# A change to a kernel

A Trainium2 kernel in raw Bass for eight cores. Each change is traced through the code before it is run; then its result is given, and at the end why.

## The inputs

From the reference program:

~~~python
D_MODEL = 1024
BATCH = 16
SEQ = 2048
DEPTH = 2
D_FF = ((8 * D_MODEL // 3 + 255) // 256) * 256
D_CONV = D_MODEL // 2
CONV_WIDTH = 31
D_SHORT = D_MODEL // 4
SHORT_WIDTH = 3
D_POOL = D_MODEL // 4
POOL_WINDOWS = (2, 4, 8, 16)
POOL_GROUPS = len(POOL_WINDOWS)
POOL_GROUP_DIM = D_POOL // POOL_GROUPS
N_BRANCH = 3
IN_COLS = 2 * D_CONV + 3 * D_SHORT + D_POOL + N_BRANCH * D_MODEL
EPS = 1e-6
_SPLITS = list(np.cumsum([D_CONV, D_CONV, D_SHORT, D_SHORT, D_SHORT, D_POOL]).tolist())
def setup_inputs(seed: int = 0) -> dict:
    key = jax.random.key(seed)
    ks = jax.random.split(key, 24)
    def dense(k, shape):
        return jax.random.normal(k, shape, jnp.float32) * (shape[-2] ** -0.5)
    def gain(k, shape, s=0.05):
        return 1.0 + s * jax.random.normal(k, shape, jnp.float32)
    def small(k, shape, s=0.02):
        return s * jax.random.normal(k, shape, jnp.float32)
    return {
        "x": jax.random.normal(ks[0], (BATCH, SEQ, D_MODEL), jnp.float32),
        "norm_ffn1_g": gain(ks[1], (DEPTH, D_MODEL)),
        "ffn1_w_gate": dense(ks[2], (DEPTH, D_MODEL, D_FF)),
        "ffn1_w_up": dense(ks[3], (DEPTH, D_MODEL, D_FF)),
        "ffn1_w_down": dense(ks[4], (DEPTH, D_FF, D_MODEL)),
        "norm_mix_g": gain(ks[5], (DEPTH, D_MODEL)),
        "w_in": dense(ks[6], (DEPTH, D_MODEL, IN_COLS)),
        "conv_dw": jax.random.normal(ks[7], (DEPTH, CONV_WIDTH, D_CONV), jnp.float32) * (CONV_WIDTH ** -0.5),
        "conv_b": small(ks[8], (DEPTH, D_CONV)),
        "conv_ln_g": gain(ks[9], (DEPTH, D_CONV)),
        "conv_ln_b": small(ks[10], (DEPTH, D_CONV)),
        "w_pa": dense(ks[11], (DEPTH, D_CONV, D_MODEL)),
        "short_dw": jax.random.normal(ks[12], (DEPTH, SHORT_WIDTH, D_SHORT), jnp.float32) * (SHORT_WIDTH ** -0.5),
        "w_pb": dense(ks[13], (DEPTH, D_SHORT, D_MODEL)),
        "pool_w": dense(ks[14], (DEPTH, POOL_GROUPS, POOL_GROUP_DIM, POOL_GROUP_DIM)),
        "pool_scale": gain(ks[15], (DEPTH, D_POOL), 0.1),
        "w_pc": dense(ks[16], (DEPTH, D_POOL, D_MODEL)),
        "w_o": dense(ks[17], (DEPTH, D_MODEL, D_MODEL)),
        "norm_ffn2_g": gain(ks[18], (DEPTH, D_MODEL)),
        "ffn2_w_gate": dense(ks[19], (DEPTH, D_MODEL, D_FF)),
        "ffn2_w_up": dense(ks[20], (DEPTH, D_MODEL, D_FF)),
        "ffn2_w_down": dense(ks[21], (DEPTH, D_FF, D_MODEL)),
        "final_norm_g": gain(ks[22], (D_MODEL,)),
    }
~~~

## The kernel

This version passes the check below. Parts that the changes do not touch are left out, as marked.

~~~python
import numpy as np
from contextlib import ExitStack
import concourse.bass as bass
import concourse.mybir as mybir
from concourse.bass_utils import run_bass_kernel_spmd
F32 = mybir.dt.float32
F32R = mybir.dt.float32r
BF16 = mybir.dt.bfloat16
ALU = mybir.AluOpType
AF = mybir.ActivationFunctionType
D_MODEL = 1024
BATCH = 16
SEQ = 2048
DEPTH = 2
D_FF = 2816
FC = D_FF // 128
KC = D_MODEL // 128
EPS = 1e-6
N_CORES = 8
TT = 512
NT = 2
T = TT * NT
HALVES = SEQ // T
FFN_GROUPS = [list(range(0, 11)), list(range(11, 22))]
NS = 8
UCOLS = 2048
CW = 31
HA = CW - 1
HU = 16
HB = 2
PL = 168
NP = DEPTH * PL + 8
P_N1, P_NM, P_N2, P_CW, P_CB, P_LG, P_LB, P_SW, P_PS = 0, 8, 16, 24, 148, 152, 156, 160, 166
NCONST = 32
W_IN_ORDER = [14, 15, 4, 0, 5, 1, 6, 2, 7, 3, 10, 12, 8, 11, 13, 9]
def _kxn_block(w, cidx):
    k = w.shape[0] // 128
    blk = w[:, cidx * 128:(cidx + 1) * 128].reshape(k, 128, 128)
    return np.ascontiguousarray(blk.transpose(1, 0, 2)).reshape(128, k * 128)
# ... lines 40 to 43 left out
        which = stage[4]
# ... lines 45 to 54 left out
def unit_rows(depth):
    rows = {}
    for l in range(depth):
        for stage in (("F", 0, 0, l, 1), ("M1", 0, 0, l), ("M2", 0, 0, l), ("F", 0, 0, l, 2)):
            for u in stage_units(stage):
                rows[u] = len(rows)
    return rows
def unit_cols(u):
    return len(u[3]) * 128 if u[0] == "wd" else UCOLS
# ... lines 64 to 97 left out
def build_poolw(inp, depth):
    pw = np.zeros((128, depth, 256), np.float32)
    for l in range(depth):
        for g in range(4):
            c, gg = g // 2, g % 2
            pw[gg * 64:(gg + 1) * 64, l, c * 128 + gg * 64:c * 128 + (gg + 1) * 64] = inp["pool_w"][l][g]
    return pw
def build_params(inp, depth):
    p = np.zeros((128, NP), np.float32)
    def pc(v):
        return np.ascontiguousarray(np.asarray(v, np.float32).reshape(-1, 128).T)
# ... lines 109 to 123 left out
def build_consts():
    c = np.zeros((128, NCONST), np.float32)
    wins = {(0, 0): 2, (0, 1): 4, (1, 0): 8, (1, 1): 16}
    for ch in range(2):
        for hf in range(2):
            w = wins[(ch, hf)]
            for t in range(16):
                c[hf * 64:(hf + 1) * 64, ch * 16 + t] = 1.0 / min(t + 1, w)
    return c
F, M1, M2 = "F", "M1", "M2"
STAGES = [
# ... lines 135 to 142 left out
]
N_ACT = 2 * len(FFN_GROUPS[0])
N_FIRST = 6
N_SLOT = 2 * (N_ACT + NT * KC)
CONV_OPS = 4 * CW
CONV_PRE = 8
def norm_after(stage):
    kind, s, hf, l = stage[:4]
    if kind == M2:
        return ("f2", s, hf, l)
    if stage[4] == 1:
        return ("mx", s, hf, l)
    return ("f1", s, hf, l + 1) if l + 1 < DEPTH else ("fin", s, hf, l)
def norm_of(stage):
    return ("f%d" % stage[4],) + stage[1:4]
def fresh(i):
    nxt = STAGES[i + 1] if i + 1 < len(STAGES) else None
    return norm_of(nxt) if nxt and nxt[0] == F and nxt[3:] == (0, 1) else None
def carried(i):
    if not i:
        return norm_of(STAGES[0])
    return fresh(i - 1) if STAGES[i - 1][0] == M1 else norm_after(STAGES[i - 1])
def carry_at(i):
    return 1 if i else 3
def gate_steps(i, g):
    n = len(FFN_GROUPS[g])
    nfb = N_FIRST if g == 0 and carried(i) == norm_of(STAGES[i]) else 0
    return ([(f, tt) for tt in range(NT) for f in range(nfb)]
            + [(f, tt) for f in range(nfb, n) for tt in range(NT)])
class Behind:
    def __init__(self, m):
        first, last = STAGES.index((M1,) + m), STAGES.index((M2,) + m)
        self.m = m
        self.stages = [i for i in range(first, last) if STAGES[i][0] == F]
        self.slots = N_SLOT * len(self.stages)
        end = self.slots - 1 if len(self.stages) == 1 else 116
        weight = []
        for i in self.stages:
            first = [2.7] * N_ACT
            if carried(i) is not None:
                first[2:4] = [0.0, 0.0]
            weight += first + [1.65] * (NT * KC) + [2.7] * N_ACT
            weight += [1.65] * (KC + 3) + [0.0] * 4 + [1.65]
        total = sum(weight[:end + 1])
        self.cum, t = [], 0.0
        for w in weight:
            t += w
            self.cum.append(min(CONV_OPS, CONV_PRE + round((CONV_OPS - CONV_PRE) * t / total)))
        self.done = [min(n for n in range(self.slots) if self.cum[n] >= (j + 1) * CW) for j in range(4)]
    def slot(self, i, n):
        return self.stages.index(i) * N_SLOT + n
    def conv(self, n):
        return range(self.cum[n - 1] if n else CONV_PRE, self.cum[n])
    def sums(self, n):
        return [j for j in range(1, 4) if self.done[j] + 1 == n]
    def step(self, n):
        return n - self.done[3] - 1
    def inside(self, step):
        return self.done[3] + 1 + step < self.slots
MIXERS = [st[1:4] for st in STAGES if st[0] == M1]
BEHIND = {m: Behind(m) for m in MIXERS}
def behind(i):
    for m in MIXERS:
        if i in BEHIND[m].stages:
            return BEHIND[m]
    return None
LN_SUM, LN_MM, LN_STAT, LN_RSTD, LN_A0, LN_S0, LN_A1, LN_S1 = 0, 3, 4, 5, 7, 8, 8, 9
class Count:
    def __init__(self, sem, known, step=1):
        self.sem, self.known, self.step = sem, known, step
        self.n, self.seen = 0, {}
    def mark(self, *key):
        self.n += self.step
        assert key not in self.seen, key
        self.seen[key] = self.n
        return self.step
    def at(self, *key):
        return self.known[key] if self.known else 1
class Ring:
    def __init__(self, size, known):
        self.size, self.known, self.turn, self.seen = size, known, [], {}
    def take(self, place, name, *key):
        n = len(self.turn)
        self.turn.append((name, key))
        self.seen[place] = n % self.size
        return n % self.size, (self.turn[n - self.size] if n >= self.size else None)
    def of(self, *place):
        return self.known[place] if self.known else 0
SEMS = ("gate up wd stat win lnmm poolmm tgmm ymm wo "
        "sq silu ln rs aga cg u lnsq lnl lnr aact pp tg "
        "const h act xup halo aa cb sbb u_halo s p r conv lnm lnq lnv lnsub lnap ysum tgs mg fin "
        "acc lns lnvs "
        "params consts poolw x0 x1 xs0 xs1").split()
DMA_SEMS = ("params", "consts", "poolw", "x0", "x1", "xs0", "xs1")
def build_program(depth, known=None):
    known = known or {}
    nc = bass.Bass("TRN2", target_bir_lowering=False)
    rows = unit_rows(depth)
    units = [(i, u) for i, st in enumerate(STAGES) for u in stage_units(st)]
    n_tiles = 2 * HALVES
    xT = nc.dram_tensor("xT", [n_tiles, 128, KC, T], F32, kind="ExternalInput").ap()
    wstream = nc.dram_tensor("wstream", [len(rows), 128, UCOLS], F32, kind="ExternalInput").ap()
    poolw_d = nc.dram_tensor("poolw", [128, depth, 256], F32, kind="ExternalInput").ap()
    params_d = nc.dram_tensor("params", [128, NP], F32, kind="ExternalInput").ap()
    consts_d = nc.dram_tensor("consts", [128, NCONST], F32, kind="ExternalInput").ap()
    yT = nc.dram_tensor("yT", [n_tiles, 128, KC, T], F32, kind="ExternalOutput").ap()
    xs_d = nc.dram_tensor("xs", [2, 128, KC, T], F32, kind="Internal").ap()
    es = ExitStack()
    with es:
        def sb(name, shape, dt):
            return es.enter_context(nc.sbuf_tensor(name, shape, dt))
        x = sb("x", [128, KC, T], F32)
        hs = [sb("h%d" % s, [128, KC, T], BF16) for s in range(2)]
        ring = sb("ring", [128, NS, UCOLS], BF16)
        sc = sb("sc", [128, 4, TT], F32)
        acc = sb("acc", [128, TT], F32)
# ... lines 259 to 261 left out
        lnv = sb("lnv", [128, NT, TT], F32)
        params = sb("params_sb", [128, NP], F32)
        consts = sb("consts_sb", [128, NCONST], F32)
        poolw = sb("poolw_sb", [128, depth, 256], BF16)
        cb2 = sb("cb2", [128, depth, 4], F32)
        ones = sb("ones", [128, 128], F32)
        epsc = sb("epsc", [128, 2], F32)
        a_flat = sb("a", [128, 4 * (T + HA)], F32)
        co_v = sb("co", [128, 4, T], F32)
        R3 = sb("R3", [128, 7168], F32)
        a_act = sb("a_act", [128, 4, T], BF16)
        sbb = sb("sbb", [128, 2, T], BF16)
        pp = sb("pp", [128, 2, T], BF16)
        halo_a = sb("halo_a", [128, 2, depth, 4, HA], F32)
        halo_cb = sb("halo_cb", [128, 2, depth, 2, HB], F32)
        halo_u = sb("halo_u", [128, 2, depth, 2, HU], F32)
        ps = es.enter_context(nc.psum_tensor("ps", [128, 8, TT], F32))
        act_v = R3[:, 0:5632].bitcast(BF16).rearrange("p (f t) -> p f t", f=11)
        a_v = a_flat[:, :].rearrange("p (c t) -> p c t", c=4)
        tgs = [v[:, 0:3 * 2 * TT].rearrange("p (i r t) -> p i r t", i=3, r=2) for v in (R3, a_flat)]
        mg_v = R3[:, 3072:7168].bitcast(BF16).rearrange("p (c t) -> p c t", c=KC)
        cb_v = R3[:, 0:2 * (T + HB)].rearrange("p (c t) -> p c t", c=2)
        s_v = R3[:, 2056:2056 + 2 * TT].rearrange("p (r t) -> p r t", r=2)
        r1_v = R3[:, 0:T + HU]
        r2_v = R3[:, 1040:1040 + T + HU]
        u_v = R3[:, 3080:3080 + 2 * (T + HU)].rearrange("p (c t) -> p c t", c=2)
        p_v = R3[:, 5160:5160 + T].bitcast(BF16).rearrange("p (c t) -> p c t", c=2)
        c16_v = R3[:, 6184:6200]
        corr_v = consts[:, 0:32].rearrange("p (c t) -> p c t", c=2)
        cnt = {nm: Count(es.enter_context(nc.semaphore("s_" + nm)), known.get(nm), 16 if nm in DMA_SEMS else 1)
               for nm in SEMS}
        slot_sem = [es.enter_context(nc.semaphore("s_ring%d" % i)) for i in range(NS)]
        banks = Ring(8, known.get("banks"))
        scr = Ring(4, known.get("scr"))
        accrs = Ring(3, known.get("accrs"))
        used = [None] * len(units)
        used_known = known.get("used")
        def tsl(tt):
            return slice(tt * TT, (tt + 1) * TT)
        def col(c):
            return params[:, c:c + 1]
        def tensor_program(e):
            unit = [0]
            seen_h = set()
            def next_unit(i, kind):
                n = unit[0]
                unit[0] = n + 1
                assert units[n][0] == i and units[n][1][0] == kind, (units[n], i, kind)
                return n
            def loaded(n):
                if used[n] is None:
                    e.wait_ge(slot_sem[n % NS], 16 * (n // NS + 1))
                    used[n] = ()
            def wslot(n, c0):
                return ring[:, n % NS, c0:c0 + 128]
            def take(name, *key):
                b, old = banks.take((name,) + key, name, *key)
                if old is not None:
                    e.wait_ge(cnt[old[0]].sem, cnt[old[0]].at(*old[1]))
                return b
            def stat(nk, tt):
                b = take("ln", nk, tt)
                e.wait_ge(cnt["acc"].sem, cnt["acc"].at(nk, tt, KC - 1))
                e.matmul(ps[:, b, :], ones[:, :].bitcast(F32R), accr[:, accrs.of("acc", nk, tt), :].bitcast(F32R),
                         start=True, stop=True).then_inc(cnt["stat"].sem, cnt["stat"].mark(nk, tt))
            def ln_mm(m, tt):
                for name, free in (("lns", "lnm"), ("lnvs", "lnv")):
                    b = take(free, m, tt)
                    e.wait_ge(cnt[name].sem, cnt[name].at(m, tt, 3))
                    e.matmul(ps[:, b, :], ones[:, :].bitcast(F32R),
                             accr[:, accrs.of(name, m, tt), :].bitcast(F32R), start=True,
                             stop=True).then_inc(cnt["lnmm"].sem, cnt["lnmm"].mark(name, m, tt))
            def with_h(s, nk, n, c0, tt, b):
                loaded(n)
                for kc in range(KC):
                    if (nk, tt, kc) not in seen_h:
                        seen_h.add((nk, tt, kc))
                        e.wait_ge(cnt["h"].sem, cnt["h"].at(nk, tt, kc))
                    mm = e.matmul(ps[:, b, :], wslot(n, c0 + kc * 128), hs[s][:, kc, tsl(tt)],
                                  start=(kc == 0), stop=(kc == KC - 1))
                return mm
            def ffn(i, st):
                s = st[1]
                nk, carry, bh = norm_of(st), carried(i), behind(i)
                slot = 0
                for g, grp in enumerate(FFN_GROUPS):
                    gu = [next_unit(i, "gu") for _ in grp]
                    for k, (f, tt) in enumerate(gate_steps(i, g)):
# ... lines 350 to 355 left out
                        used[gu[f]] = ("up", (i, g, f, NT - 1))
                        if g == 0 and k == carry_at(i) and carry is not None:
                            stat(carry, 1)
                        if bh is not None and bh.step(bh.slot(i, slot)) == LN_MM:
# ... lines 360 to 363 left out
                    for tt in range(NT):
                        for d in range(KC):
                            b = take("xup", i, g, tt, d)
                            loaded(wds[d])
                            for f in range(len(grp)):
                                if d == 0:
                                    e.wait_ge(cnt["act"].sem, cnt["act"].at(i, g, f, tt))
                                mm = e.matmul(ps[:, b, :], wslot(wds[d], f * 128),
                                              act_v[:, f, tsl(tt)], start=(f == 0), stop=(f == len(grp) - 1))
                            mm.then_inc(cnt["wd"].sem, cnt["wd"].mark(i, g, tt, d))
                            if g == 1 and tt == 1 and d == 1:
# ... lines 375 to 381 left out
            def mix_in(i, st):
                m, s = st[1:4], st[1]
                nk, carry, new = ("mx",) + st[1:4], carried(i), fresh(i)
                def chunk(n, o, tt, name, *key):
                    b = take(name, *key)
                    mm = with_h(s, nk, n, o * 1024, tt, b)
                    mm.then_inc(cnt["win"].sem, cnt["win"].mark(name, *key))
                    used[n] = ("win", (name,) + key)
# ... lines 390 to 415 left out
                if i == 1:
                    e.wait_ge(cnt["poolw"].sem, cnt["poolw"].at())
                for c in range(2):
                    for tt in range(NT):
                        b = take("pp", m, c, tt)
                        if tt == 0:
                            e.wait_ge(cnt["p"].sem, cnt["p"].at(m, c))
                        e.matmul(ps[:, b, :], poolw[:, st[3], c * 128:(c + 1) * 128], p_v[:, c, tsl(tt)],
                                 start=True, stop=True).then_inc(cnt["poolmm"].sem, cnt["poolmm"].mark(m, c, tt))
            def mix_out(i, st):
                m, s = st[1:4], st[1]
                nk, carry, bh = ("mx",) + st[1:4], carried(i), BEHIND[m]
                na, nb = [None] * KC, [None] * KC
                def gates(j):
# ... lines 430 to 444 left out
                def ys(j):
                    for tt in range(NT):
                        for k, (src, nk_, off) in enumerate(((a_act, 4, 1024), (sbb, 2, 1536), (pp, 2, 1792))):
# ... lines 448 to 452 left out
                            for kc in range(nk_):
                                if j == 0 and k == 0:
                                    e.wait_ge(cnt["aact"].sem, cnt["aact"].at(m, kc, tt))
                                mm = e.matmul(ps[:, b, :], wslot(nb[j], off + kc * 128), src[:, kc, tsl(tt)],
                                              start=(kc == 0), stop=(kc == nk_ - 1))
                            mm.then_inc(cnt["ymm"].sem, cnt["ymm"].mark(m, j, tt, k))
# ... lines 459 to 465 left out
                for tt in range(NT):
                    for d in range(KC):
                        b = take("xup", i, 0, tt, d)
                        loaded(wos[d // 2])
                        for kc in range(KC):
                            if d == 0:
                                e.wait_ge(cnt["mg"].sem, cnt["mg"].at(m, kc, tt))
                            mm = e.matmul(ps[:, b, :], wslot(wos[d // 2], (d % 2) * 1024 + kc * 128),
                                          mg_v[:, kc, tsl(tt)], start=(kc == 0), stop=(kc == KC - 1))
                        mm.then_inc(cnt["wo"].sem, cnt["wo"].mark(i, tt, d))
                        if tt == 1 and d == 1:
                            stat(norm_after(st), 0)
                for k, n in enumerate(wos):
                    used[n] = ("wo", (i, NT - 1, 2 * k + 1))
            e.wait_ge(cnt["const"].sem, cnt["const"].at("ones"))
            stat(norm_of(STAGES[0]), 0)
            for i, st in enumerate(STAGES):
                (ffn if st[0] == F else mix_in if st[0] == M1 else mix_out)(i, st)
            stat(norm_after(STAGES[-1]), 1)
            assert unit[0] == len(units)
        def scalar_program(e):
            def scratch(place, name, *key):
                k, old = scr.take(place, name, *key)
                if old is not None:
                    e.wait_ge(cnt[old[0]].sem, cnt[old[0]].at(*old[1]))
                return k
            def square(nk, tt, c):
                k = scratch(("sq", nk, tt, c), "acc", nk, tt, max(c, 1))
                e.activation(out=sc[:, k, :], in_=x[:, c, tsl(tt)], func=AF.Square).then_inc(
                    cnt["sq"].sem, cnt["sq"].mark(nk, tt, c))
            def squares_of_new(stage, tt):
                i = STAGES.index(stage)
                nm = "x%d" % tt
                for c in range(KC):
                    e.wait_ge(cnt[nm].sem, cnt[nm].at(i, c if i == 0 and tt == 0 else 0))
                    square(norm_of(stage), tt, c)
            def rstd(nk, tt):
                e.wait_ge(cnt["stat"].sem, cnt["stat"].at(nk, tt))
                e.activation(out=rs[:, tt, :], in_=ps[:, banks.of("ln", nk, tt), :], func=AF.Ln, bias=epsc[:, 0:1],
                             scale=1.0 / D_MODEL).then_inc(cnt["ln"].sem, cnt["ln"].mark(nk, tt))
                e.wait_ge(cnt["ln"].sem, cnt["ln"].at(nk, tt))
                e.activation(out=rs[:, tt, :], in_=rs[:, tt, :], func=AF.Exp, scale=-0.5).then_inc(
                    cnt["rs"].sem, cnt["rs"].mark(nk, tt))
            def ln_square(m, j):
                for tt in range(NT):
                    for jj in ((0, 1) if j == 1 else (j,)):
                        e.wait_ge(cnt["conv"].sem, cnt["conv"].at(m, jj, CW - 1))
                        k = scratch(("lnsq", m, tt, jj), "lnvs", m, tt, j)
                        e.activation(out=sc[:, k, :], in_=co_v[:, jj, tsl(tt)], func=AF.Square).then_inc(
                            cnt["lnsq"].sem, cnt["lnsq"].mark(m, tt, jj))
            def ln_rstd(m, tt):
                e.wait_ge(cnt["lnv"].sem, cnt["lnv"].at(m, tt))
                e.activation(out=lnv[:, tt, :], in_=lnv[:, tt, :], func=AF.Ln, bias=epsc[:, 1:2],
                             scale=1.0).then_inc(cnt["lnl"].sem, cnt["lnl"].mark(m, tt))
                e.wait_ge(cnt["lnl"].sem, cnt["lnl"].at(m, tt))
                e.activation(out=lnv[:, tt, :], in_=lnv[:, tt, :], func=AF.Exp, scale=-0.5).then_inc(
                    cnt["lnr"].sem, cnt["lnr"].mark(m, tt))
            def ln_silu(m, tt):
                pb = m[2] * PL
                for j in range(4):
                    e.wait_ge(cnt["lnap"].sem, cnt["lnap"].at(m, j, tt))
                    e.activation(out=a_act[:, j, tsl(tt)], in_=co_v[:, j, tsl(tt)], func=AF.Silu,
                                 bias=col(pb + P_LB + j), scale=col(pb + P_LG + j)).then_inc(
                        cnt["aact"].sem, cnt["aact"].mark(m, j, tt))
            def ln_behind(bh, n):
                for j in bh.sums(n):
                    ln_square(bh.m, j)
                if bh.step(n) == LN_RSTD:
                    ln_rstd(bh.m, 0)
                    ln_rstd(bh.m, 1)
                if bh.step(n) == LN_S0:
                    ln_silu(bh.m, 0)
                if bh.step(n) == LN_S1:
                    ln_silu(bh.m, 1)
            def ffn(i, st):
                nk, carry, bh, nxt = norm_of(st), carried(i), behind(i), norm_after(st)
                slot = 0
                for g, grp in enumerate(FFN_GROUPS):
                    for k, (f, tt) in enumerate(gate_steps(i, g)):
# ... lines 545 to 548 left out
                        if g == 0 and i == 0 and k == 0:
                            squares_of_new(st, 1)
                        if g == 0 and k == carry_at(i) and carry is not None:
                            rstd(carry, 1)
                        if bh is not None:
# ... lines 554 to 565 left out
            def mix_in(i, st):
                m, l = st[1:4], st[3]
                carry, new = carried(i), fresh(i)
                def evac(name, out, func, *key, **kw):
                    e.wait_ge(cnt["win"].sem, cnt["win"].at(name, *key))
                    e.activation(out=out, in_=ps[:, banks.of(name, *key), :], func=func, **kw).then_inc(
                        cnt[name].sem, cnt[name].mark(*key))
                def new_squares(tt, c0, c1):
                    nm = "x%d" % tt
                    e.wait_ge(cnt[nm].sem, cnt[nm].at(i + 1, 0))
                    for c in range(c0, c1):
                        square(new, tt, c)
# ... lines 578 to 599 left out
                for c in range(2):
                    for tt in range(NT):
                        e.wait_ge(cnt["poolmm"].sem, cnt["poolmm"].at(m, c, tt))
                        e.activation(out=pp[:, c, tsl(tt)], in_=ps[:, banks.of("pp", m, c, tt), :], func=AF.Copy,
                                     scale=col(l * PL + P_PS + c)).then_inc(cnt["pp"].sem, cnt["pp"].mark(m, c, tt))
            def mix_out(i, st):
                m = st[1:4]
                carry, bh, nxt = carried(i), BEHIND[m], norm_after(st)
                if not bh.inside(LN_SUM):
                    ln_square(m, 3)
# ... lines 610 to 613 left out
                                e.wait_ge(cnt["conv"].sem, cnt["conv"].at(m, 3, CW - 1))
                            if j > 1:
                                e.wait_ge(cnt["mg"].sem, cnt["mg"].at(m, j - 2, tt))
                            e.wait_ge(cnt["tgmm"].sem, cnt["tgmm"].at(m, j, tt, k))
                            e.activation(out=tgs[j % 2][:, k, tt, :], in_=ps[:, banks.of("tg", m, j, tt, k), :],
                                         func=AF.Tanh, scale=0.5).then_inc(
                                cnt["tg"].sem, cnt["tg"].mark(m, j, tt, k))
                        if j == 1 and tt == 0 and not bh.inside(LN_S0):
                            ln_silu(m, 0)
                        if j == 1 and tt == 1 and not bh.inside(LN_S1):
                            ln_silu(m, 1)
                    if j == 0:
                        if not bh.inside(LN_RSTD):
                            ln_rstd(m, 0)
                            ln_rstd(m, 1)
                        if carry is not None:
                            rstd(carry, 1)
                for tt in range(NT):
                    for d in range(KC):
                        e.wait_ge(cnt["xup"].sem, cnt["xup"].at(i, 0, tt, d))
                        square(nxt, tt, d)
                        if tt == 1 and d == 1:
                            rstd(nxt, 0)
            e.wait_ge(cnt["params"].sem, cnt["params"].at())
            e.wait_ge(cnt["const"].sem, cnt["const"].at("eps"))
            squares_of_new(STAGES[0], 0)
            rstd(norm_of(STAGES[0]), 0)
            for i, st in enumerate(STAGES):
                (ffn if st[0] == F else mix_in if st[0] == M1 else mix_out)(i, st)
            rstd(norm_after(STAGES[-1]), 1)
        def vector_program(e):
            def apply(nk, tt, c0=0, c1=KC):
                name, s, hf, l = nk
                gcol = {"f1": l * PL + P_N1, "mx": l * PL + P_NM, "f2": l * PL + P_N2, "fin": depth * PL}[name]
                e.wait_ge(cnt["rs"].sem, cnt["rs"].at(nk, tt))
                for c in range(c0, c1):
                    if name == "fin":
                        e.scalar_tensor_tensor(out=x[:, c, tsl(tt)], in0=x[:, c, tsl(tt)], scalar=col(gcol + c),
                                               in1=rs[:, tt, :], op0=ALU.mult, op1=ALU.mult).then_inc(
                            cnt["fin"].sem, cnt["fin"].mark(nk, tt, c))
                    else:
                        e.scalar_tensor_tensor(out=hs[s][:, c, tsl(tt)], in0=x[:, c, tsl(tt)], scalar=col(gcol + c),
                                               in1=rs[:, tt, :], op0=ALU.mult, op1=ALU.mult).then_inc(
                            cnt["h"].sem, cnt["h"].mark(nk, tt, c))
            def conv(m, n):
                j, k = n // CW, n % CW
                w = col(m[2] * PL + P_CW + n)
                if k == 0:
                    op = e.tensor_scalar(co_v[:, j, :], a_v[:, j, 0:T], w, cb2[:, m[2], j:j + 1], op0=ALU.mult,
                                         op1=ALU.add)
                else:
                    e.wait_ge(cnt["conv"].sem, cnt["conv"].at(m, j, k - 1))
                    op = e.scalar_tensor_tensor(out=co_v[:, j, :], in0=a_v[:, j, k:k + T], scalar=w,
                                                in1=co_v[:, j, :], op0=ALU.mult, op1=ALU.add)
                op.then_inc(cnt["conv"].sem, cnt["conv"].mark(m, j, k))
# ... lines 669 to 681 left out
            def ln_apply(m, tt):
                e.wait_ge(cnt["lnr"].sem, cnt["lnr"].at(m, tt))
                for j in range(4):
                    e.tensor_tensor(out=co_v[:, j, tsl(tt)], in0=co_v[:, j, tsl(tt)], in1=lnm[:, tt, :],
                                    op=ALU.subtract).then_inc(cnt["lnsub"].sem, cnt["lnsub"].mark(m, j, tt))
                for j in range(4):
                    e.wait_ge(cnt["lnsub"].sem, cnt["lnsub"].at(m, j, tt))
                    e.tensor_tensor(out=co_v[:, j, tsl(tt)], in0=co_v[:, j, tsl(tt)], in1=lnv[:, tt, :],
                                    op=ALU.mult).then_inc(cnt["lnap"].sem, cnt["lnap"].mark(m, j, tt))
            def run_behind(bh, n):
                for c in bh.conv(n):
                    conv(bh.m, c)
                if bh.step(n) == LN_STAT:
                    ln_stat(bh.m, 0)
                    ln_stat(bh.m, 1)
                if bh.step(n) == LN_A0:
                    ln_apply(bh.m, 0)
                if bh.step(n) == LN_A1:
                    ln_apply(bh.m, 1)
            def ffn(i, st):
                nk, carry, bh, nxt = norm_of(st), carried(i), behind(i), norm_after(st)
                slot = 0
                for g, grp in enumerate(FFN_GROUPS):
                    for k, (f, tt) in enumerate(gate_steps(i, g)):
                        e.wait_ge(cnt["silu"].sem, cnt["silu"].at(i, g, f, tt))
                        e.wait_ge(cnt["up"].sem, cnt["up"].at(i, g, f, tt))
                        e.tensor_tensor(out=act_v[:, f, tsl(tt)], in0=sc[:, scr.of("silu", i, g, f, tt), :],
                                        in1=ps[:, banks.of("act", i, g, f, tt), :], op=ALU.mult).then_inc(
                            cnt["act"].sem, cnt["act"].mark(i, g, f, tt))
                        if g == 0 and k == carry_at(i) + 1 and carry is not None:
                            apply(carry, 1, 0, 4)
                        if g == 0 and k == carry_at(i) + 2 and carry is not None:
                            apply(carry, 1, 4, 8)
                        if bh is not None:
                            run_behind(bh, bh.slot(i, slot))
                        slot += 1
                    for tt in range(NT):
                        for d in range(KC):
                            e.wait_ge(cnt["wd"].sem, cnt["wd"].at(i, g, tt, d))
                            e.scalar_tensor_tensor(out=x[:, d, tsl(tt)], in0=ps[:, banks.of("xup", i, g, tt, d), :],
                                                   scalar=0.5, in1=x[:, d, tsl(tt)], op0=ALU.mult,
                                                   op1=ALU.add).then_inc(cnt["xup"].sem, cnt["xup"].mark(i, g, tt, d))
                            if g == 1 and tt == 1 and 3 <= d < 7:
                                apply(nxt, 0, 2 * (d - 3), 2 * (d - 2))
                            if bh is not None:
                                run_behind(bh, bh.slot(i, slot))
                            slot += 1
            def mix_in(i, st):
                m, s, half, l = st[1:4], st[1], st[2], st[3]
                carry, new = carried(i), fresh(i)
                pb = l * PL
                before = [st_ for st_ in STAGES[:i] if st_[0] == M2]
                if before:
                    e.wait_ge(cnt["mg"].sem, cnt["mg"].at(before[-1][1:4], KC - 1, NT - 1))
                for j in range(4):
# ... lines 737 to 748 left out
                def tick(op):
                    op.then_inc(cnt["r"].sem, cnt["r"].mark(m, rn[0]))
                    rn[0] += 1
                def after_tick():
                    e.wait_ge(cnt["r"].sem, cnt["r"].at(m, rn[0] - 1))
                W = T + HU
# ... lines 755 to 796 left out
                def value(j, tt):
                    e.wait_ge(cnt["aga"].sem, cnt["aga"].at(m, j, tt))
                    e.wait_ge(cnt["win"].sem, cnt["win"].at("aa", m, j, tt))
                    e.scalar_tensor_tensor(out=a_v[:, j, HA + tt * TT:HA + (tt + 1) * TT],
                                           in0=sc[:, scr.of("aga", m, j, tt), :], scalar=1.0,
                                           in1=ps[:, banks.of("aa", m, j, tt), :], op0=ALU.add,
                                           op1=ALU.mult).then_inc(cnt["aa"].sem, cnt["aa"].mark(m, j, tt))
                    if tt == NT - 1 and half == 0:
                        e.wait_ge(cnt["aa"].sem, cnt["aa"].at(m, j, tt))
                        e.tensor_copy(halo_a[:, s, l, j, :], a_v[:, j, T:T + HA])
                value(0, 0)
                value(1, 0)
                if carry is not None:
                    apply(carry, 1, 0, 4)
                value(2, 0)
                if carry is not None:
                    apply(carry, 1, 4, 8)
                value(3, 0)
                pool_sums(0, False)
# ... lines 816 to 831 left out
                def product(c, tt):
                    e.wait_ge(cnt["cg"].sem, cnt["cg"].at(m, c, tt))
                    e.wait_ge(cnt["win"].sem, cnt["win"].at("cb", m, c, tt))
                    e.tensor_tensor(out=cb_v[:, c, HB + tt * TT:HB + (tt + 1) * TT], in0=sc[:, scr.of("cg", m, c, tt), :],
                                    in1=ps[:, banks.of("cb", m, c, tt), :], op=ALU.mult).then_inc(
                        cnt["cb"].sem, cnt["cb"].mark(m, c, tt))
                    if tt == NT - 1 and half == 0:
                        e.wait_ge(cnt["cb"].sem, cnt["cb"].at(m, c, tt))
                        e.tensor_copy(halo_cb[:, s, l, c, :], cb_v[:, c, T:T + HB])
# ... lines 841 to 854 left out
                def short_out(c, tt):
                    e.wait_ge(cnt["s"].sem, cnt["s"].at(m, c, tt, 2))
                    e.wait_ge(cnt["win"].sem, cnt["win"].at("sbb", m, c, tt))
                    e.tensor_tensor(out=sbb[:, c, tsl(tt)], in0=s_v[:, tt, :], in1=ps[:, banks.of("sbb", m, c, tt), :],
                                    op=ALU.mult).then_inc(cnt["sbb"].sem, cnt["sbb"].mark(m, c, tt))
                n = 0
                e.wait_ge(cnt["halo"].sem, cnt["halo"].at("a", m, 3))
                for c in range(2):
# ... lines 863 to 866 left out
                    if c == 0 and new is not None:
                        apply(new, 0)
                    for tt in range(NT):
                        short_conv(c, tt)
# ... lines 871 to 874 left out
            def mix_out(i, st):
                m = st[1:4]
                carry, bh, nxt = carried(i), BEHIND[m], norm_after(st)
                if not bh.inside(LN_STAT):
                    ln_stat(m, 0)
# ... lines 880 to 884 left out
                if carry is not None:
                    apply(carry, 1)
                for j in range(KC):
                    tgj = tgs[j % 2]
                    for tt in range(NT):
# ... lines 890 to 900 left out
                        e.wait_ge(cnt["tgs"].sem, cnt["tgs"].at(m, j, tt))
                        e.tensor_tensor(out=mg_v[:, j, tsl(tt)], in0=tgj[:, 0, tt, :], in1=tgj[:, 2, tt, :],
                                        op=ALU.add).then_inc(cnt["mg"].sem, cnt["mg"].mark(m, j, tt))
                for tt in range(NT):
                    nm = "x%d" % tt
                    if i in x_loads:
                        e.wait_ge(cnt[nm].sem, cnt[nm].at(i, 0))
                    for d in range(KC):
                        e.wait_ge(cnt["wo"].sem, cnt["wo"].at(i, tt, d))
                        e.scalar_tensor_tensor(out=x[:, d, tsl(tt)], in0=ps[:, banks.of("xup", i, 0, tt, d), :],
                                               scalar=0.5, in1=x[:, d, tsl(tt)], op0=ALU.mult, op1=ALU.add).then_inc(
                            cnt["xup"].sem, cnt["xup"].mark(i, 0, tt, d))
                        if tt == 1 and d >= 4:
                            apply(nxt, 0, 2 * (d - 4), 2 * (d - 3))
            e.memset(ones[:, :], 1.0).then_inc(cnt["const"].sem, cnt["const"].mark("ones"))
            e.memset(epsc[:, 0:1], EPS).then_inc(cnt["const"].sem, cnt["const"].mark("eps1"))
            e.memset(epsc[:, 1:2], 4.0 * EPS).then_inc(cnt["const"].sem, cnt["const"].mark("eps"))
            e.wait_ge(cnt["params"].sem, cnt["params"].at())
            e.wait_ge(cnt["consts"].sem, cnt["consts"].at())
            for l in range(depth):
                e.tensor_scalar(cb2[:, l, :], params[:, l * PL + P_CB:l * PL + P_CB + 4], 2.0, None,
                                op0=ALU.mult).then_inc(cnt["const"].sem, cnt["const"].mark("cb2", l))
            e.wait_ge(cnt["const"].sem, cnt["const"].at("cb2", depth - 1))
            apply(norm_of(STAGES[0]), 0)
            for i, st in enumerate(STAGES):
                (ffn if st[0] == F else mix_in if st[0] == M1 else mix_out)(i, st)
            apply(norm_after(STAGES[-1]), 1)
        def gpsimd_program(e):
            issued = [0]
            last_sum = [None]
            def issue():
                n = issued[0]
                if n >= len(units):
                    return
                issued[0] = n + 1
                if n >= NS:
                    name, key = used_known[n - NS] if used_known else ("up", (0, 0, 0, 0))
                    e.wait_ge(cnt[name].sem, cnt[name].at(*key))
                cols = unit_cols(units[n][1])
                e.dma_start(out=ring[:, n % NS, 0:cols], in_=wstream[rows[units[n][1]]][:, 0:cols]).then_inc(
                    slot_sem[n % NS], 16)
            def rounded(place, *key):
                k, old = accrs.take(place, *key)
                if old is not None:
                    e.wait_ge(cnt[old[0]].sem, cnt[old[0]].at(*old[1]))
                return accr[:, k, :].bitcast(F32R)
            def add_square(nk, tt, c):
                if c == 0:
                    return
                a = sc[:, scr.of("sq", nk, tt, 0), :] if c == 1 else acc[:, :]
                out = acc[:, :] if c < KC - 1 else rounded(("acc", nk, tt), "stat", nk, tt)
                e.wait_ge(cnt["sq"].sem, cnt["sq"].at(nk, tt, c))
                if last_sum[0] is not None:
                    e.wait_ge(cnt["acc"].sem, cnt["acc"].at(*last_sum[0]))
                e.tensor_tensor(out=out, in0=a, in1=sc[:, scr.of("sq", nk, tt, c), :], op=ALU.add).then_inc(
                    cnt["acc"].sem, cnt["acc"].mark(nk, tt, c))
                last_sum[0] = (nk, tt, c)
            def ln_sums(m, j):
                for tt in range(NT):
                    e.wait_ge(cnt["conv"].sem, cnt["conv"].at(m, j, CW - 1))
                    if j > 1:
                        e.wait_ge(cnt["lns"].sem, cnt["lns"].at(m, tt, j - 1))
                    a = co_v[:, 0, tsl(tt)] if j == 1 else lnm[:, tt, :]
                    out = lnm[:, tt, :] if j < 3 else rounded(("lns", m, tt), "lnmm", "lns", m, tt)
                    e.tensor_tensor(out=out, in0=a, in1=co_v[:, j, tsl(tt)], op=ALU.add).then_inc(
                        cnt["lns"].sem, cnt["lns"].mark(m, tt, j))
                    e.wait_ge(cnt["lnsq"].sem, cnt["lnsq"].at(m, tt, j))
                    if j > 1:
                        e.wait_ge(cnt["lnvs"].sem, cnt["lnvs"].at(m, tt, j - 1))
                    a = sc[:, scr.of("lnsq", m, tt, 0), :] if j == 1 else lnv[:, tt, :]
                    out = lnv[:, tt, :] if j < 3 else rounded(("lnvs", m, tt), "lnmm", "lnvs", m, tt)
                    e.tensor_tensor(out=out, in0=a, in1=sc[:, scr.of("lnsq", m, tt, j), :], op=ALU.add).then_inc(
                        cnt["lnvs"].sem, cnt["lnvs"].mark(m, tt, j))
            def ffn(i, st):
                bh, nxt = behind(i), norm_after(st)
                slot = 0
                for g, grp in enumerate(FFN_GROUPS):
                    for k, (f, tt) in enumerate(gate_steps(i, g)):
                        if tt == NT - 1:
                            issue()
                        if g == 0 and i == 0 and k == 0:
                            for c in range(KC):
                                add_square(norm_of(st), 1, c)
                        if bh is not None:
                            for j in bh.sums(bh.slot(i, slot)):
                                ln_sums(bh.m, j)
                        slot += 1
                    for tt in range(NT):
                        for d in range(KC):
                            if g == 1:
                                add_square(nxt, tt, d)
                            if bh is not None:
                                for j in bh.sums(bh.slot(i, slot)):
                                    ln_sums(bh.m, j)
                            if tt == NT - 1:
                                issue()
                            slot += 1
            def mix_in(i, st):
                new = fresh(i)
                for k in range(8):
                    issue()
                    if new is not None and k < 4:
                        add_square(new, 0, 2 * k)
                        add_square(new, 0, 2 * k + 1)
                    if new is not None and k == 6:
                        for c in range(KC):
                            add_square(new, 1, c)
            def mix_out(i, st):
                m = st[1:4]
                if not BEHIND[m].inside(LN_SUM):
                    ln_sums(m, 3)
                for j in range(KC):
                    issue()
                    issue()
                for tt in range(NT):
                    for d in range(KC):
                        add_square(norm_after(st), tt, d)
                        if tt == NT - 1 and d % 2:
                            issue()
            e.dma_start(out=poolw[:, :, :], in_=poolw_d).then_inc(cnt["poolw"].sem, cnt["poolw"].mark())
            for n in range(NS):
                issue()
            for c in range(KC):
                add_square(norm_of(STAGES[0]), 0, c)
            for i, st in enumerate(STAGES):
                (ffn if st[0] == F else mix_in if st[0] == M1 else mix_out)(i, st)
            assert issued[0] == len(units)
        x_users = [i for i, st in enumerate(STAGES) if st[0] != M1]
        x_moves = [(a, b) for a, b in zip(x_users, x_users[1:]) if STAGES[a][1:3] != STAGES[b][1:3]]
        x_loads = [b for a, b in x_moves]
        def sync_program(e):
            def store(i, tt):
                st = STAGES[i]
                nm = "xs%d" % tt
                nk = norm_after(st)
                if nk[0] == "fin":
                    e.wait_ge(cnt["fin"].sem, cnt["fin"].at(nk, tt, KC - 1))
                    to = yT[st[1] * HALVES + st[2], :, :, tsl(tt)]
                else:
                    e.wait_ge(cnt["xup"].sem, cnt["xup"].at(i, 1, tt, KC - 1))
                    to = xs_d[st[1], :, :, tsl(tt)]
                e.dma_start(out=to, in_=x[:, :, tsl(tt)]).then_inc(cnt[nm].sem, cnt[nm].mark(i))
            def load(i, tt):
                st = STAGES[i]
                nm = "x%d" % tt
                src = xT[st[1] * HALVES + st[2]] if st[0] == F else xs_d[st[1]]
                e.dma_start(out=x[:, :, tsl(tt)], in_=src[:, :, tsl(tt)]).then_inc(cnt[nm].sem, cnt[nm].mark(i, 0))
            for c in range(KC):
                e.dma_start(out=x[:, c, tsl(0)], in_=xT[0, :, c, tsl(0)]).then_inc(cnt["x0"].sem, cnt["x0"].mark(0, c))
            e.dma_start(out=params[:, :], in_=params_d).then_inc(cnt["params"].sem, cnt["params"].mark())
            e.dma_start(out=consts[:, :], in_=consts_d).then_inc(cnt["consts"].sem, cnt["consts"].mark())
            load(0, 1)
            for a, b in x_moves:
                for tt in range(NT):
                    store(a, tt)
                    nk = norm_after(STAGES[a])
                    if nk[0] != "fin":
                        e.wait_ge(cnt["h"].sem, cnt["h"].at(nk, tt, KC - 1))
                    e.wait_ge(cnt["xs%d" % tt].sem, cnt["xs%d" % tt].at(a))
                    load(b, tt)
            for tt in range(NT):
                store(len(STAGES) - 1, tt)
            for tt in range(NT):
                e.wait_ge(cnt["xs%d" % tt].sem, cnt["xs%d" % tt].at(len(STAGES) - 1))
        block = es.enter_context(nc.Block())
        block.tensor(tensor_program)
        block.scalar(scalar_program)
        block.vector(vector_program)
        block.gpsimd(gpsimd_program)
        block.sync(sync_program)
    counts = {nm: c.seen for nm, c in cnt.items()}
    counts["banks"], counts["scr"], counts["accrs"], counts["used"] = banks.seen, scr.seen, accrs.seen, used
    return nc, counts
def _to_tiles(xc):
    nseq = xc.shape[0]
    v = xc.reshape(nseq, HALVES, T, KC, 128)
    v = v.transpose(0, 1, 4, 3, 2)
    return np.ascontiguousarray(v).reshape(nseq * HALVES, 128, KC, T)
def _from_tiles(yt, nseq):
    v = yt.reshape(nseq, HALVES, 128, KC, T).transpose(0, 1, 4, 3, 2)
    return np.ascontiguousarray(v).reshape(nseq, SEQ, D_MODEL)
def kernel(**inputs):
# ... lines 1083 to 1086 left out
    pw = build_poolw(inp, DEPTH)
    params = build_params(inp, DEPTH)
    consts = build_consts()
    _, counts = build_program(DEPTH)
    nc, _ = build_program(DEPTH, counts)
    in_maps = []
    for i in range(N_CORES):
        xt = _to_tiles(x[i * seq_per_core:(i + 1) * seq_per_core])
        in_maps.append({"xT": xt, "wstream": ws, "poolw": pw, "params": params, "consts": consts})
    res = run_bass_kernel_spmd(nc, in_maps, core_ids=list(range(N_CORES)))
    outs = [_from_tiles(np.asarray(r["yT"]), seq_per_core) for r in res.results]
    return np.concatenate(outs, axis=0).astype(np.float32)
~~~

## The check

Each version is built for the chip and then run in the instruction-level simulator with its race detector on. The run must end, and the outputs must be finite and agree with the reference within bounds. A version can fail by a data race, a semaphore race, a deadlock, NaN or inf, wrong values, a read of memory that it has not written, or a refusal by the build. The simulator fills memory that was never written with NaN and refuses most reads of bytes that still belong to an earlier tile. The race detector takes semaphore waits and drains, with what follows from them, as order. Queue order serves between TensorE's matmuls and transposes, except in the row-tile case below; on another engine it does not order a compute instruction's write after an earlier compute instruction's read, whatever the distance. It also counts as data races, when nothing orders them, two engines on one PSUM bank and 32-partition quadrant, reads included; two matmuls from different row tiles of one tiling mode into one bank and quadrant; and two Pool instructions in which different Q7 cores both read or both write the same 16 partitions, the cores being counted from each operand's start partition. A wait on an engine's compute instruction covers its earlier compute instructions. Most reads of SBUF or PSUM bytes last written under another tensor's name are refused, padding included.

## Change 1, to the kernel above

~~~diff
--- before.py
+++ after.py
@@ -163,10 +163,12 @@
         return norm_of(STAGES[0])
     return fresh(i - 1) if STAGES[i - 1][0] == M1 else norm_after(STAGES[i - 1])
 def carry_at(i):
-    return 1 if i else 3
+    return 1 if i else 2
 def gate_steps(i, g):
     n = len(FFN_GROUPS[g])
-    nfb = N_FIRST if g == 0 and carried(i) == norm_of(STAGES[i]) else 0
+    nfb = 0
+    if g == 0 and carried(i) == norm_of(STAGES[i]):
+        nfb = N_FIRST if i else 4
     return ([(f, tt) for tt in range(NT) for f in range(nfb)]
             + [(f, tt) for f in range(nfb, n) for tt in range(NT)])
 class Behind:
@@ -497,7 +499,7 @@
                 i = STAGES.index(stage)
                 nm = "x%d" % tt
                 for c in range(KC):
-                    e.wait_ge(cnt[nm].sem, cnt[nm].at(i, c if i == 0 and tt == 0 else 0))
+                    e.wait_ge(cnt[nm].sem, cnt[nm].at(i, c if i == 0 else 0))
                     square(norm_of(stage), tt, c)
             def rstd(nk, tt):
                 e.wait_ge(cnt["stat"].sem, cnt["stat"].at(nk, tt))
@@ -634,10 +636,10 @@
                         square(nxt, tt, d)
                         if tt == 1 and d == 1:
                             rstd(nxt, 0)
-            e.wait_ge(cnt["params"].sem, cnt["params"].at())
             e.wait_ge(cnt["const"].sem, cnt["const"].at("eps"))
             squares_of_new(STAGES[0], 0)
             rstd(norm_of(STAGES[0]), 0)
+            e.wait_ge(cnt["params"].sem, cnt["params"].at())
             for i, st in enumerate(STAGES):
                 (ffn if st[0] == F else mix_in if st[0] == M1 else mix_out)(i, st)
             rstd(norm_after(STAGES[-1]), 1)
@@ -978,9 +980,6 @@
                     for k, (f, tt) in enumerate(gate_steps(i, g)):
                         if tt == NT - 1:
                             issue()
-                        if g == 0 and i == 0 and k == 0:
-                            for c in range(KC):
-                                add_square(norm_of(st), 1, c)
                         if bh is not None:
                             for j in bh.sums(bh.slot(i, slot)):
                                 ln_sums(bh.m, j)
@@ -1017,11 +1016,16 @@
                         add_square(norm_after(st), tt, d)
                         if tt == NT - 1 and d % 2:
                             issue()
-            e.dma_start(out=poolw[:, :, :], in_=poolw_d).then_inc(cnt["poolw"].sem, cnt["poolw"].mark())
-            for n in range(NS):
-                issue()
+            issue()
             for c in range(KC):
                 add_square(norm_of(STAGES[0]), 0, c)
+            issue()
+            issue()
+            e.dma_start(out=poolw[:, :, :], in_=poolw_d).then_inc(cnt["poolw"].sem, cnt["poolw"].mark())
+            for c in range(KC):
+                add_square(norm_of(STAGES[0]), 1, c)
+            for n in range(3, NS):
+                issue()
             for i, st in enumerate(STAGES):
                 (ffn if st[0] == F else mix_in if st[0] == M1 else mix_out)(i, st)
             assert issued[0] == len(units)
@@ -1049,7 +1053,9 @@
                 e.dma_start(out=x[:, c, tsl(0)], in_=xT[0, :, c, tsl(0)]).then_inc(cnt["x0"].sem, cnt["x0"].mark(0, c))
             e.dma_start(out=params[:, :], in_=params_d).then_inc(cnt["params"].sem, cnt["params"].mark())
             e.dma_start(out=consts[:, :], in_=consts_d).then_inc(cnt["consts"].sem, cnt["consts"].mark())
-            load(0, 1)
+            e.wait_ge(slot_sem[1], 16)
+            for c in range(KC):
+                e.dma_start(out=x[:, c, tsl(1)], in_=xT[0, :, c, tsl(1)]).then_inc(cnt["x1"].sem, cnt["x1"].mark(0, c))
             for a, b in x_moves:
                 for tt in range(NT):
                     store(a, tt)
~~~

### Trace

1. The hunks, in the diff's order.
 - `carry_at`: stage 0 goes from 3 to 2. It moves `stat`, `rstd` and the two `apply(carry, 1, ...)` halves.
 - `gate_steps`: for stage 0 `nfb` falls from 6 to 4; other stages with such a prefix keep 6.
 - `squares_of_new`: stage 0 now waits on `x1` per chunk as well.
 - Scalar prologue: the `params` wait moves behind the first `rstd`.
 - Pool `ffn`: the tile-1 `add_square` loop at stage 0, k = 0 is removed.
 - Pool prologue: unit 0, tile-0 sums, units 1 and 2, poolw, tile-1 sums, units 3 to 7.
 - Sync: `load(0, 1)` becomes a wait on `slot_sem[1]` and eight chunk DMAs on `x1`.

2. The steps of stage 0, group 0. `carried(0)` returns `norm_of(STAGES[0])`, which equals `norm_of(STAGES[i])` at i = 0, so `nfb = 4`, and `n` is 11. The list is k=0 (0,0), k=1 (1,0), k=2 (2,0), k=3 (3,0), k=4 (0,1), k=5 (1,1), and so on; after k=7 come (4,0), (4,1), ending at k=21 with (10,1). Before the change the first tt=1 step was k=6. The total of 22 steps is unchanged, so `N_ACT` still fits.

3. Positions derived from `carry_at(0) = 2`. TensorE runs `stat(carry, 1)` after step 2. ScalarE runs `rstd(carry, 1)` in step 2. VectorE runs `apply(carry, 1, 0, 4)` at `k == carry_at(i) + 1`, which is 3, and `apply(carry, 1, 4, 8)` at `k == carry_at(i) + 2`, which is 4. The question is whether these land before the first step that needs tile 1.

4. Can step 2 be reached? TensorE uses units 0, 1 and 2 for steps 0 to 2. Pool issues unit 0 first, then tile-0 sums, then units 1 and 2. The tile-0 sums need `sq`, which needs `x0`, whose eight DMAs are issued by sync before its new wait. ScalarE no longer waits for `params` there, and its prologue `rstd` reads nothing of `params`; its `epsc` is covered by the `eps` wait. Step 2 is reachable as far as these lines go.

5. Does sync's `wait_ge(slot_sem[1], 16)` close a cycle? Unit 1's DMA follows the tile-0 sums and depends on no `x1` data. The wait is met. Unit 9 raises the same semaphore to 32, but it is issued only after unit 1's last "up" at tt=1, which needs tile 1 and hence this very wait. No second increment can meet it.

6. Are tile-1 sums reachable from Pool? They wait on `sq`, produced by `squares_of_new(st, 1)` in ScalarE step 0. Scratch turns: tile-0 squares are turns 0 to 7, the silu of step 0 presumably turn 8 (lines 545 to 548 are left out), and tile-1 squares 9 to 16. Turn 12 would wait on the multiply of step 0, which VectorE reaches after the prologue `apply`, using only unit 0. Pool frees the others by `acc`. Removing the k=0 loop leaves every (nk, 1, c) mark made once, in the prologue, so counts stay consistent.

7. The `x1` chunks share one semaphore with waits at 16, 32, up to 128. The Trainium skill's DMA page warns that two DMAs in flight on one semaphore can fill each other's count, so a wait at 16 need not mean chunk 0 has landed. The same shape exists on `x0` and is accepted by the given check for the printed kernel, on the same issuing queue. On the chip the hazard is real; as a finding of this check it is possible rather than certain. Marks are (0, c), and later loads mark (i, 0), so no key repeats.

8. Now VectorE around step 4. The order inside one trip is: `e.wait_ge(cnt["silu"].sem, ...at(i, g, f, tt))`, `e.wait_ge(cnt["up"].sem, ...at(i, g, f, tt))`, the `act` multiply, then the two `apply` tests. At k=3 the multiply is for (3,0), then `apply(carry, 1, 0, 4)` writes h chunks 0 to 3 of tile 1. The `h` count is 8 from the prologue plus 4, so 12.

9. At k=4 VectorE waits first for silu and up of (f=0, tt=1). Chunks 4 to 7 of tile 1 come from `apply(carry, 1, 4, 8)`, which stands after those waits in the same trip. No other printed call writes them: `apply(norm_of(STAGES[0]), 0)` covers tile 0 only.

10. What do gate and up of (0,1) need? The matmul lines 350 to 355 are left out, but the printed helper `with_h` takes `nk` and `tt`, and waits `cnt["h"].at(nk, tt, kc)` for each kc from 0 to 7 on first sight. For tile 1 that is h ≥ 9 up to 16. The contraction reads all eight chunks of `hs[s]`, so no order of the hidden lines lets it finish with chunks 0 to 3. TensorE passes kc 3 at h = 12 and stops at kc 4, waiting for 13.

11. Could some slack release it? VectorE is one in-order queue and is held at silu and up of (0,1). ScalarE is held for the gate of (0,1). TensorE is held for h = 13. Pool's first loop `issue()` is unit 8 at k=4, which waits for up (0,1) under `used`. All rest on the second `apply`, which VectorE issues only after its wait. Nothing else increments `h`.

12. Check against the earlier constants: with `carry_at` 3 and 6 leading steps, the halves fell at k=4 and k=5, and the first tile-1 step was k=6. For later stages with such a prefix, halves fall at k=2 and k=3 before k=6. Only stage 0 is broken: halves at 3 and 4, tile 1 at 4. The margin is short by one step.

13. Remaining places. The moved `params` wait still precedes all ScalarE uses of `col`, which start in mixer stages. The poolw DMA still precedes its matmul wait. The sync stores follow behind. No tensor size changes.

14. Weighing: the cycle VectorE → TensorE → VectorE at step 4 is certain on every schedule and arrives in the first stage. The shared `x1` semaphore is only a possible complaint, with an accepted twin. The forecast is a hang in stage 0, with `h` stuck at 12.

Verdict before the run: it deadlocks (chance of passing: 3 in 100).

### Result

The version failed with a semaphore race.

~~~text
SemaphoreRace: Activation (I-29667) waits for semaphore $151 s_x0 >= 16, which can be met by SP (I-47444) (incremented it to 16) and also by SP (I-47450) (incremented it to 112): on hardware the wait may pass after either.
~~~

## Trying a fix

ScalarE's wait is for `s_x0` >= 16; SP's DMA for chunk 0 brings it to 16, the one for chunk 6 to 112. A DMA's sixteen increments come from engines that finish independently, so a later chunk's can fill chunk 0's count. The kernel had the `params` wait ahead of these waits, and SP issues `params` after all eight chunks, so it covered them. Change 1 moved it behind the first `rstd`. Restoring it would not cover `x1`, issued after `params` with the same chunk counts. The repair must give each chunk DMA of both tiles its own semaphore, which keeps the chunk waits and the moved wait. Separately, the cycle of trace steps 9 to 11 remains: five leading steps put tile 1 at k=5, after the second `apply` at k=4.

~~~diff
--- before.py
+++ after.py
@@ -169,5 +169,5 @@
     nfb = 0
     if g == 0 and carried(i) == norm_of(STAGES[i]):
-        nfb = N_FIRST if i else 4
+        nfb = N_FIRST if i else 5
     return ([(f, tt) for tt in range(NT) for f in range(nfb)]
             + [(f, tt) for f in range(nfb, n) for tt in range(NT)])
@@ -236,5 +236,7 @@
         "acc lns lnvs "
         "params consts poolw x0 x1 xs0 xs1").split()
-DMA_SEMS = ("params", "consts", "poolw", "x0", "x1", "xs0", "xs1")
+X_SEMS = ["x%dc%d" % (tt, c) for tt in range(NT) for c in range(KC)]
+SEMS += X_SEMS
+DMA_SEMS = ("params", "consts", "poolw", "x0", "x1", "xs0", "xs1") + tuple(X_SEMS)
 def build_program(depth, known=None):
     known = known or {}
@@ -498,7 +500,7 @@
             def squares_of_new(stage, tt):
                 i = STAGES.index(stage)
-                nm = "x%d" % tt
                 for c in range(KC):
-                    e.wait_ge(cnt[nm].sem, cnt[nm].at(i, c if i == 0 else 0))
+                    nm = "x%d" % tt if i else "x%dc%d" % (tt, c)
+                    e.wait_ge(cnt[nm].sem, cnt[nm].at(i, 0))
                     square(norm_of(stage), tt, c)
             def rstd(nk, tt):
@@ -1051,10 +1053,12 @@
                 e.dma_start(out=x[:, :, tsl(tt)], in_=src[:, :, tsl(tt)]).then_inc(cnt[nm].sem, cnt[nm].mark(i, 0))
             for c in range(KC):
-                e.dma_start(out=x[:, c, tsl(0)], in_=xT[0, :, c, tsl(0)]).then_inc(cnt["x0"].sem, cnt["x0"].mark(0, c))
+                nm = "x0c%d" % c
+                e.dma_start(out=x[:, c, tsl(0)], in_=xT[0, :, c, tsl(0)]).then_inc(cnt[nm].sem, cnt[nm].mark(0, 0))
             e.dma_start(out=params[:, :], in_=params_d).then_inc(cnt["params"].sem, cnt["params"].mark())
             e.dma_start(out=consts[:, :], in_=consts_d).then_inc(cnt["consts"].sem, cnt["consts"].mark())
             e.wait_ge(slot_sem[1], 16)
             for c in range(KC):
-                e.dma_start(out=x[:, c, tsl(1)], in_=xT[0, :, c, tsl(1)]).then_inc(cnt["x1"].sem, cnt["x1"].mark(0, c))
+                nm = "x1c%d" % c
+                e.dma_start(out=x[:, c, tsl(1)], in_=xT[0, :, c, tsl(1)]).then_inc(cnt[nm].sem, cnt[nm].mark(0, 0))
             for a, b in x_moves:
                 for tt in range(NT):
~~~

Each new semaphore receives one DMA's 16 and is waited for at 16, so no other increment can meet a wait. The later loads alone use `s_x0` and `s_x1`. Sixteen more semaphores make 79 named ones, below the 256 on the core, of which some are reserved. With `nfb` at 5 VectorE issues tile 1's halves at k=3 and k=4, before k=5 needs them. The remaining risk is a left-out line that waits for stage 0 on `x0` or `x1`, or another fault hidden so far; a pass is likely. Chance of passing: 85 in 100.

The patched version passed the check.

The run confirms that with sixteen own semaphores and `nfb` at 5 nothing is reported; the patched version was not run on a chip. The semaphores cure the race and keep the chunk waits. Neither hunk was tested alone, so the hang that `nfb` addresses is recounted, not shown. The patch gives up one step of the shortened prefix, 5 against 4; by the printed step order `carry_at(0)` at 1 would also put both halves before k=4, but it was not run. Separate semaphores were not the only cure for the race, as the "must" above suggests: one wait for all 128 of a tile leaves no increment uncounted, but it gives up the chunk waits.

## Why change 1 failed

The rule that decides: a wait for at least a count is safe from an increment it did not count when that increment is ordered after the wait or after the counted increments. Neither held between the chunk loads, and after change 1 no earlier wait of ScalarE covered them. Before the change, the `params` wait, on a DMA that SP issues after all eight tile-0 loads on the same queue, put those loads ahead of ScalarE's first chunk wait, so the chunk waits had nothing left to decide.

A chip is harmed: the Trainium skill's DMA page says that completions of one in-flight DMA can fill another's count on a shared semaphore, and reports stale data on trn2. `square` could read chunk 0 before it landed.

The trace in hindsight. Step 7 went wrong: "The same shape exists on `x0` and is accepted by the given check for the printed kernel". It assumed that this acceptance carried over, without asking what had ordered the loads. Step 4 had recorded that ScalarE "no longer waits for `params` there", and step 13 tested the moved wait only against `col`. SP's printed order would have shown the lost order. Step 7 cited the right hazard, but on `x1`, and called it only possible; step 14 repeated this with "an accepted twin". The split of `x1` made the same fault there; the message does not name it.

The hang of steps 8 to 12 recounts correctly. It is likely real but was not observed, since the race was reported instead. The patched version ran to the end with `nfb` at 5, so it does not have it. Step 14 ranked it first although ScalarE's `x0` waits are met in the prologue, before any step of stage 0.

To carry over. When a wait is moved later, list every earlier DMA of the issuing queue that it covered, not only the data it names. Recheck any semaphore that several of those DMAs share and that is then waited on at intermediate counts.
